# A change to a kernel

A Trainium2 kernel in Tile for eight cores. Each change is traced through the code before it is run; then its result is given, and at the end why.

## The inputs

From the reference program:

~~~python
D_MODEL = 1024
BATCH = 1
SEQ = 1024
DEPTH = 1
N_META = 16
EPS = 1e-6
MLA_HEADS = 8
Q_LORA_RANK = 384
KV_LORA_RANK = 256
QK_NOPE_DIM = 128
QK_ROPE_DIM = 64
V_HEAD_DIM = 128
MLA_WIDTH = MLA_HEADS * V_HEAD_DIM
ROPE_THETA = 10000.0
Q_BLOCK = 128
HGRN_KEY_DIM = 128
HGRN_HEADS = D_MODEL // HGRN_KEY_DIM
HGRN_VAL_DIM = D_MODEL // HGRN_HEADS
HGRN_K_WIDTH = HGRN_HEADS * HGRN_KEY_DIM
HGRN_V_WIDTH = HGRN_HEADS * HGRN_VAL_DIM
CHUNK = 64
SUB_CHUNK = 16
N_SUB = CHUNK // SUB_CHUNK
HGRN_PAD = CHUNK - N_META
D_FF = -(-8 * D_MODEL // (3 * 256)) * 256
IN_SIZES = [Q_LORA_RANK, KV_LORA_RANK, QK_ROPE_DIM,
            HGRN_K_WIDTH, HGRN_K_WIDTH, HGRN_K_WIDTH, HGRN_V_WIDTH, HGRN_V_WIDTH,
            D_MODEL, D_MODEL]
IN_WIDTH = int(sum(IN_SIZES))
IN_SPLIT = [int(v) for v in np.cumsum(IN_SIZES)[:-1]]
kernel_name = "hybrid_mla_hgrn2_gated_encoder"
_drawn_inputs = setup_float32
def setup_float32(seed: int = 0) -> dict:
    key = jax.random.key(0)
    ks = jax.random.split(key, 20)
    f32 = jnp.float32
    nrm = lambda k, shape, fan_in: jax.random.normal(k, shape, f32) * fan_in ** -0.5
    gain = lambda k, shape: 1.0 + 0.02 * jax.random.normal(k, shape, f32)
    return {
        "x": jax.random.normal(ks[0], (BATCH, SEQ, D_MODEL), f32),
        "meta_tokens": jax.random.normal(ks[1], (N_META, D_MODEL), f32),
        "g_mix_pre": gain(ks[2], (DEPTH, D_MODEL)),
        "w_in": nrm(ks[3], (DEPTH, D_MODEL, IN_WIDTH), D_MODEL),
        "g_cq": gain(ks[4], (DEPTH, Q_LORA_RANK)),
        "g_ckv": gain(ks[5], (DEPTH, KV_LORA_RANK)),
        "w_uq": nrm(ks[6], (DEPTH, Q_LORA_RANK, MLA_HEADS * (QK_NOPE_DIM + QK_ROPE_DIM)), Q_LORA_RANK),
        "w_ukv": nrm(ks[7], (DEPTH, KV_LORA_RANK, MLA_HEADS * (QK_NOPE_DIM + V_HEAD_DIM)), KV_LORA_RANK),
        "lb_logits": 0.1 * jax.random.normal(ks[8], (DEPTH + 1, 2, HGRN_K_WIDTH), f32),
        "g_hgrn": gain(ks[9], (DEPTH, HGRN_VAL_DIM)),
        "w_o": nrm(ks[10], (DEPTH, D_MODEL, D_MODEL), D_MODEL),
        "g_mix_post": gain(ks[11], (DEPTH, D_MODEL)),
        "g_ffn_pre": gain(ks[12], (DEPTH, D_MODEL)),
        "w_gate": nrm(ks[13], (DEPTH, D_MODEL, D_FF), D_MODEL),
        "w_up": nrm(ks[14], (DEPTH, D_MODEL, D_FF), D_MODEL),
        "w_down": nrm(ks[15], (DEPTH, D_FF, D_MODEL), D_FF),
        "g_ffn_post": gain(ks[16], (DEPTH, D_MODEL)),
    }
def setup_float32(seed=0):
    import zlib
    import numpy as np
    out = dict(_drawn_inputs(seed))
    spreads = {}
    factors = {'meta_tokens': 2.798,
     'g_cq': 8.0,
     'g_ckv': 8.0,
     'lb_logits': 22.475,
     'g_hgrn': 25.128,
     'g_mix_post': 3.428,
     'g_ffn_pre': 3.474,
     'g_ffn_post': 17.473}
    for name, (base, spread) in spreads.items():
        noise = np.random.default_rng([zlib.crc32(name.encode()), seed]).standard_normal(out[name].shape)
        drawn = base * np.exp(spread * noise) if base else spread * noise
        out[name] = __import__('jax').numpy.asarray(drawn.astype(out[name].dtype))
    for name, factor in factors.items():
        out[name] = (out[name] * factor).astype(out[name].dtype)
    return out
def setup_inputs():
    return {k: jnp.asarray(v).astype(jnp.bfloat16) for k, v in setup_float32(0).items()}
~~~

## The kernel

This version passes the check below. Parts that the changes do not touch are left out, as marked.

~~~python
import numpy as np
import concourse.bass as bass
from concourse import mybir
from concourse.kernels.custom_comms.mesh import (
    tile_mesh_allgather_device,
    tile_mesh_alltoall_device,
)
from concourse.libnrt import (
    PhysicalAddress,
    get_dma_mask_from_physical,
    logical_to_physical_core_id,
)
BF = mybir.dt.bfloat16
F32 = mybir.dt.float32
U8 = mybir.dt.uint8
HF = mybir.dt.float16
AF = mybir.ActivationFunctionType
OP = mybir.AluOpType
AX = mybir.AxisListType
GROUPS = [list(range(8))]
L, T, M = 1040, 1024, 16
D = 1024
DFF = 2816
EPS = 1e-6
NJ = 8
SCALE = 192.0 ** -0.5
ALL = ("core_a", "core_b", "hbm")
def input_shard_spec():
    return {"w_uq": (None, None, ALL), "w_ukv": (None, None, ALL), "lb_logits": (None, None, ALL)}
def _tables():
    inv = 10000.0 ** (-np.arange(0, 64, 2, dtype=np.float32) / 64)
    ang = np.arange(L, dtype=np.float32)[:, None] * inv[None, :].astype(np.float32)
    cos, sin = np.cos(ang).T, np.sin(ang).T
    return np.concatenate([cos, cos, -sin, sin], axis=0).astype(np.float32)
def _bytes(shape, dt):
    n = int(np.prod(shape[1:])) * {BF: 2, HF: 2, F32: 4, U8: 1}[dt]
    return (n + 31) // 32 * 32
class Region:
    def __init__(self, pool, base, limit, name):
        self.pool, self.off, self.end, self.name = pool, base, base + limit, name
    def __call__(self, name, shape, dt):
        n = _bytes(shape, dt)
        assert self.off + n <= self.end, (self.name, name, self.off + n - self.end)
        t = self.pool.tile(list(shape), dt, name=name, tag=name, offset=self.off)
        self.off += n
        return t
def kernel(tc, ins, outs):
    nc = tc.nc
    V, S, G, PE, SY = nc.vector, nc.scalar, nc.gpsimd, nc.tensor, nc.sync
# ... lines 50 to 63 left out
    mf = np.tile((same & (sidx <= tidx)).astype(np.uint8), (1, 4))
    mb = np.tile((same & (sidx >= tidx)).astype(np.uint8), (1, 4))
    mask_d = nc.inline_tensor(np.concatenate([mf, mb], axis=1), name="mask_tab")
    with tc.sbuf_pool(name="ar", bufs=1) as pool, tc.psum_pool(name="ps", bufs=1) as psp:
# ... lines 68 to 71 left out
        RE = Region(pool, E0, E_N, "E")
        RH = Region(pool, H0, H_N, "H")
        RR = Region(pool, R0, R_N, "R")
        RC = Region(pool, C0, 212800 - C0, "C")
        turn = {"big": 0, "sml": 0}
        def bank(name, shape, dt, b):
            return psp.tile(list(shape), dt, name=name, tag=name, offset=2048 * b)
        def big(name):
            turn["big"] += 1
            return bank(name, [128, 1024], F32, 2 * (turn["big"] % 3))
        def sml(name, shape, dt):
            turn["sml"] += 1
            return bank(name, shape, dt, 6 + turn["sml"] % 2)
        xt = [None] * NJ
        def load_x(eng, j, n):
            t = RE("x%d" % j, [128, n, 1024], BF)
            eng.dma_start(t[:], x[j * 128:(j + n) * 128, :].rearrange("(b p) d -> p b d", p=128))
            for i in range(n):
                xt[j + i] = t[:, i, :]
        ident = RC("ident", [128, 128], BF)
# ... lines 92 to 112 left out
        def load_head(s):
            SY.dma_start(wh[:, :, s * 128:(s + 1) * 128], w7[:, :, s, bass.ds(pid * 128, 128)])
# ... lines 115 to 149 left out
        def load_wg(k):
            wg[k] = pool.tile([128, DFF], BF, name="wg%d" % k, tag="wg%d" % k, offset=E0 + 2 * DFF * k)
            SY.dma_start(wg[k][:], wgs[:, k, :])
# ... lines 153 to 164 left out
        def after(b, a):
            tc.add_manual_dep(b.ins, a.ins.name, nosync, reason="order")
            return b
        def rstd(o, i, eps):
            p, n = o.shape[0], o.shape[1]
            V.tensor_scalar(o, i, eps, None, OP.add)
            G.tensor_tensor(o, o, mhalf[0:p, 0:n], OP.pow)
        junk = RH("junk", [128, 1024], BF)
        junkv = pool.tile([128, 1024], BF, name="junkv", tag="junkv", offset=RH.off + 8256)
# ... lines 174 to 180 left out
        tps = {}
        def nsq(idx, eng):
            src = tiles[idx][0]
            if eng is S:
                S.activation(junk[:], src, AF.Square, accum_out=ssx[:, idx:idx + 1])
            else:
                V.scalar_tensor_tensor(junkv[:], src, 1.0, src, OP.mult, OP.mult, accum_out=ssx[:, idx:idx + 1])
            G.tensor_scalar(rsx[:, idx:idx + 1], ssx[:, idx:idx + 1], D * EPS, None, OP.add)
            rs_last[0] = G.tensor_tensor(rsx[:, idx:idx + 1], rsx[:, idx:idx + 1], mhalf[:, 0:1], OP.pow)
        rs_last = [None]
        dum0 = bank("dum0", [128, 512], F32, 6)
        def spin(n):
            for _ in range(n):
                PE.matmul(dum0[:], ident[:], rst[:, 0:512], start=True, stop=True)
        def ntr(idx):
            src, np_, col = tiles[idx]
            dg = dg_[idx % 3]
            V.tensor_scalar(dg[:, 0:np_], identh[:, 0:np_], rsx[:, idx:idx + 1], 32.0, OP.mult, OP.mult)
            turn["big"] += 1
            b = 2 * (turn["big"] % 3)
            tp = [bank("tp%d_%d" % (idx, i), [128, 4, 128], F32, b + i) for i in range(2)]
            for k in range(8):
                PE.matmul(tp[k // 4][:, k % 4, 0:np_], src[:, k * 128:(k + 1) * 128], dg[:, 0:np_], start=True, stop=True)
            tps[idx] = tp
        def nev(idx, ks=7):
            src, np_, col = tiles[idx]
            tp = tps[idx]
            for k in range(ks, 8):
                S.activation(hnT[:, k, col:col + np_], tp[1][:, k - 4, 0:np_], AF.Copy, scale=gmix[:, k:k + 1])
            for i in range(2):
                n = 4 if i == 0 else ks - 4
                V.tensor_tensor(hnT[:, 4 * i:4 * i + n, col:col + np_], tp[i][:, 0:n, 0:np_],
                                gmb[:, 4 * i:4 * i + n, :].broadcast_to([128, n, np_]), OP.mult)
# ... lines 214 to 216 left out
        def lb_ops():
            V.tensor_tensor(lbd[:, 0:2], gmix[:, 8:10], gmix[:, 10:12], OP.subtract)
            V.tensor_tensor(lbd[:, 2:4], gmix[:, 10:12], gmix[:, 8:10], OP.subtract)
            S.activation(lb[:], lbd[:], AF.Sigmoid)
            V.tensor_scalar(noml[:], lb[:, 2:4], -1.0, None, OP.mult)
        def proj_m():
            pm = sml("pm", [128, 16], F32)
            for k in range(8):
                PE.matmul(pm[:], wh[:, k, 128:256], hnT[:, k, 0:M], start=(k == 0), stop=(k == 7))
            return lambda: S.activation(sg[0][:, 0:M], pm[:], AF.Sigmoid)
        sg_off = [RH.off, RH.off + 4160]
        sg = [RH("sg0", [128, L], F32), RH("sg1", [128, T], F32)]
# ... lines 229 to 231 left out
        def late(nm):
            o, shp = {"kq1": (wc_off, [128, T]), "th": (wc_off + 2048, [128, 8, 384]), "g1": (wc_off + 8192, [128, 8, 128])}[nm]
            return pool.tile(shp, BF, name="l_" + nm, tag="l_" + nm, offset=E0 + o)
        kk_ = [RR("k0", [128, L], BF), RR("k1", [128, T], BF)]
        qT = RR("qT", [128, T], BF)
        def proj_f(d, h):
            ps = sml("pf%d%d" % (d, h), [128, 512], F32)
            for k in range(8):
                PE.matmul(ps[:], wh[:, k, (1 + d) * 128:(2 + d) * 128], hnT[:, k, M + h * 512:M + (h + 1) * 512],
                          start=(k == 0), stop=(k == 7))
            o = (M if d == 0 else 0) + h * 512
            return lambda: S.activation(sg[d][:, o:o + 512], ps[:], AF.Sigmoid)
        ET = mybir.EngineType
        with tc.manual_schedule(engines={ET.PE, ET.Activation, ET.DVE, ET.Pool}):
# ... lines 246 to 291 left out
        for d in range(2):
            V.tensor_scalar(kk_[d][:], sg[d][:], noml[:, d:d + 1], lb[:, 2 + d:3 + d], OP.mult, OP.add)
        for d in range(2):
            ln_last = after(S.activation(sg[d][:], sg[d][:], AF.Ln, scale=lb[:, 2 + d:3 + d], bias=lb[:, d:d + 1]), sig_last)
        after(G.tensor_copy(wc[:, :, 704:736], wc[:, :, 672:704]), pow_last)
        after(G.tensor_copy(wc[:, :, 736:768], wc[:, :, 640:672]), pow_last)
        after(G.tensor_copy(wuq[:, :, 192:224], wuq[:, :, 160:192]), pow_last)
        after(G.tensor_copy(wuq[:, :, 224:256], wuq[:, :, 128:160]), pow_last)
        g2_ps = sml("g2_ps", [128, 14], BF)
        PE.transpose(g2_ps[:, 0:13], vec2[:, :], ident[0:13, 0:13])
        gc = RC("gc", [128, 5], F32)
        V.tensor_scalar(gc[:, 0:3], g2_ps[:, 0:3], float(384.0 ** 0.5), None, OP.mult)
# ... lines 304 to 329 left out
        for i in range(2):
            exp0 = after(S.activation(rsc[:, i, :], lnc[:, i, :], AF.Exp, scale=-0.5), ln_last)
        mine = RR("mine", [128, 6, 128], HF)
        cmz = RC("cmz", [128, 2, 128], HF)
        G.memset(cmz[:], 0.0)
        krT = RC("krT", [128, L], HF)
        for c in range(5):
            r = rsc[:, 0 if c < 3 else 1, :]
            V.scalar_tensor_tensor(mine[:, c, :], pcs[c][:, 0:128], gc[:, c:c + 1], r[:, 0:128], OP.mult, OP.mult)
            if c >= 3:
# ... lines 340 to 342 left out
        pkr = sml("pkr", [128, 144], F32)
        PE.matmul(pkr[:], foldT[:], rkp[:], start=True, stop=True)
        V.tensor_copy(mine[:, 5, :], pkr[:, 0:128])
        V.tensor_copy(krT[:, 0:16], pkr[:, 128:144])
        every = RR("every", [128, 8, 768], HF)
        tile_mesh_allgather_device(tc, every[:], mine[:].rearrange("p c t -> p (c t)"), "R p f -> S p R f", replica_groups=GROUPS)
        pq = big("pq")
        sq_ = late("kq1")
        for h in range(2):
            sl = slice(h * 512, (h + 1) * 512)
            for k in range(8):
                PE.matmul(pq[:, sl], wh[:, k, 0:128], hnT[:, k, M + h * 512:M + (h + 1) * 512], start=(k == 0), stop=(k == 7))
            after(S.activation(sq_[:, sl], pq[:, sl], AF.Tanh, scale=0.5), exp0)
            V.scalar_tensor_tensor(qT[:, sl], sq_[:, sl], 1.0, pq[:, sl], OP.add, OP.mult)
        vT = RR("vT", [128, 8, 128], BF)
        vm = RC("vm", [128, 128], BF)
        th = late("th")
        Gt = RC("Gt", [128, 8, 128], BF)
        tga = RC("tga", [128, 8, 128], BF)
        pvm = sml("pvm", [128, 128], F32)
        for k in range(8):
            PE.matmul(pvm[:], hnT[:, k, 0:128], wh[:, k, 384:512], start=(k == 0), stop=(k == 7))
        V.tensor_copy(vm[:], pvm[:])
        g1 = late("g1")
        def gates(jp):
            ps = big("pg%d" % jp)
            for jj in range(2):
                j = 2 * jp + jj
                p5 = ps[:, jj * 512:(jj + 1) * 512]
                for k in range(8):
                    PE.matmul(p5, hnT[:, k, M + 128 * j:M + 128 * (j + 1)], wh[:, k, 384:896],
                              start=(k == 0), stop=(k == 7))
            p3 = ps[:].rearrange("p (j c) -> p j c", j=2)
            sl = slice(2 * jp, 2 * jp + 2)
            S.activation(vT[:, sl, :], p3[:, :, 0:128], AF.Copy)
            after(S.activation(th[:, sl, :], p3[:, :, 128:512], AF.Tanh, scale=0.5), exp0)
            V.scalar_tensor_tensor(g1[:, sl, :], th[:, sl, 0:128], 1.0, p3[:, :, 128:256], OP.add, OP.mult)
        rst1 = rst[:, :]
        V.tensor_tensor_scan(b_[0][:], rst1, sg[0][:, M:L], 0.0, OP.mult, OP.add)
        V.tensor_tensor_scan(b_[1][:, ::-1], rst1, sg[1][:, ::-1], 0.0, OP.mult, OP.add)
        V.tensor_tensor_scan(bm[:], ones[:, 0:16], sg[0][:, 0:M], 0.0, OP.mult, OP.add)
        dm = RH("dm", [128, 16], F32)
        V.tensor_scalar(dm[:], bm[:], -1.0, bm[:, 15:16], OP.mult, OP.add)
        em = RH("em", [128, 16], BF)
        after(S.activation(em[:], dm[:], AF.Exp), exp0)
        ksm = RC("ksm", [128, 128], BF)
        G.memset(ksm[:], 0.0)
        V.tensor_tensor(ksm[:, 0:M], em[:], kk_[0][:, 0:M], OP.mult)
        dt_ = [pool.tile([128, T], F32, name="dt%d" % i, tag="dt%d" % i, offset=sg_off[i]) for i in range(2)]
        cnt = [0, 0]
        def dtmp():
            cnt[0] += 1
            return dt_[cnt[0] % 2]
        def etmp():
            cnt[1] += 1
            return et_[cnt[1] % 3]
        def v4(t):
            return t[:].rearrange("p (n b c) -> p n b c", b=4, c=32)
        def v3(t):
            return t[:].rearrange("p (m c) -> p m c", c=32)
        Asb, kstT, qI, Sbf = [], [], [], []
        Abuf = [RH("A%d" % d, [128, 8, 128], BF) for d in range(2)]
        ktbuf = [RH("kstT%d" % d, [128, 8, 128], BF) for d in range(2)]
        qibuf = [RH("qI%d" % d, [128, T], BF) for d in range(2)]
        shoff = {}
        def SH(nm, d):
            if nm not in shoff:
                shoff[nm] = RH.off
                RH.off += 2048
                assert RH.off <= RH.end
            return pool.tile([128, T], BF, name="%s%d" % (nm, d), tag="%s%d" % (nm, d), offset=shoff[nm])
        dec = []
        def hgrn_dir(d):
            b, k, q = b_[d], kk_[d], qT
            ko = M if d == 0 else 0
            kv = k[:, ko:ko + T]
            mid = 15 if d == 0 else 16
            end = 31 if d == 0 else 0
            order = [0, 1, 2, 3] if d == 0 else [3, 2, 1, 0]
            dr = dtmp()
            V.tensor_tensor(v3(dr), v3(b), v3(b)[:, :, mid:mid + 1].broadcast_to([128, 32, 32]), OP.subtract)
            e1, e2 = etmp(), etmp()
            after(S.activation(e1[:], dr[:], AF.Exp), exp0)
            after(S.activation(e2[:], dr[:], AF.Exp, scale=-1.0), exp0)
            qd = SH("qd", d)
            kd = SH("kd", d)
# ... lines 429 to 431 left out
            if d == 0:
                V.tensor_tensor(v4(dp)[:, :, 1:4, :], v4(b)[:, :, 1:4, :], v4(b)[:, :, 0:3, 31:32].broadcast_to([128, 8, 3, 32]), OP.subtract)
                V.tensor_copy(v4(dp)[:, :, 0, :], v4(b)[:, :, 0, :])
            else:
                V.tensor_tensor(v4(dp)[:, :, 0:3, :], v4(b)[:, :, 0:3, :], v4(b)[:, :, 1:4, 0:1].broadcast_to([128, 8, 3, 32]), OP.subtract)
                V.tensor_copy(v4(dp)[:, :, 3, :], v4(b)[:, :, 3, :])
            eP = etmp()
            after(S.activation(eP[:], dp[:], AF.Exp), exp0)
            Db = RH("Db%d" % d, [128, 8, 4], F32)
            after(S.activation(Db[:], v4(dp)[:, :, :, end], AF.Exp), exp0)
            qP = SH("qP", d)
            V.tensor_tensor(qP[:], eP[:], q[:], OP.mult)
            ds_ = dtmp()
            G.tensor_tensor(v3(ds_), v3(b)[:, :, end:end + 1].broadcast_to([128, 32, 32]), v3(b), OP.subtract)
            eS = etmp()
            after(S.activation(eS[:], ds_[:], AF.Exp), exp0)
            ks = SH("ks", d)
            V.tensor_tensor(ks[:], eS[:], kv, OP.mult)
            r0, r1, r2, r3 = order
            Nm = RH("Nm%d" % d, [128, 8, 4], F32)
            Mm = RH("Mm%d" % d, [128, 8, 4], F32)
            Km = RH("Km%d" % d, [128, 8, 4], F32)
            G.memset(Nm[:], 1.0)
            G.memset(Mm[:], 1.0)
            G.memset(Km[:], 1.0)
            G.tensor_copy(Nm[:, :, r1], Db[:, :, r0])
            G.tensor_tensor(Nm[:, :, r2], Db[:, :, r0], Db[:, :, r1], OP.mult)
            G.tensor_tensor(Nm[:, :, r3], Nm[:, :, r2], Db[:, :, r2], OP.mult)
            dc = RH("dec%d" % d, [128, 8], F32)
            G.tensor_tensor(dc[:], Nm[:, :, r3], Db[:, :, r3], OP.mult)
            dec.append(dc)
            G.tensor_copy(Mm[:, :, r2], Db[:, :, r3])
            G.tensor_tensor(Mm[:, :, r1], Db[:, :, r3], Db[:, :, r2], OP.mult)
            G.tensor_tensor(Mm[:, :, r0], Mm[:, :, r1], Db[:, :, r1], OP.mult)
            G.tensor_copy(Km[:, :, r0], Db[:, :, r1])
            G.tensor_copy(Km[:, :, r3], Db[:, :, r2])
            def mulb(eng, o, i, m):
                eng.tensor_tensor(v4(o), v4(i), m[:, :, :].unsqueeze(3).broadcast_to([128, 8, 4, 32]), OP.mult)
            kst = SH("kst", d)
            mulb(G, kst, ks, Mm)
            qi = qibuf[d]
            mulb(G, qi, qP, Nm)
            qI.append(qi)
            lo = slice(0, 2) if d == 0 else slice(2, 4)
            hi = slice(2, 4) if d == 0 else slice(0, 2)
            kq = SH("kq", d)
            V.tensor_tensor(v4(kq)[:, :, lo, :], v4(ks)[:, :, lo, :], Km[:, :, lo].unsqueeze(3).broadcast_to([128, 8, 2, 32]), OP.mult)
            V.tensor_tensor(v4(kq)[:, :, hi, :], v4(qP)[:, :, hi, :], Km[:, :, hi].unsqueeze(3).broadcast_to([128, 8, 2, 32]), OP.mult)
            A = Abuf[d]
            G.memset(A[:], 0.0)
            Asb.append(A)
            def mm(half):
                pl1 = sml("pl1_%d%d" % (d, half), [128, 4, 128], F32)
                pl2 = sml("pl2_%d%d" % (d, half), [128, 4, 64], F32)
                for n4 in range(4):
                    n = half * 4 + n4
                    c = slice(n * 128, (n + 1) * 128)
                    PE.matmul(pl1[:, n4, :], ks[:, c], qP[:, c], start=True, stop=True)
                for n4 in range(4):
                    n = half * 4 + n4
                    c = slice(n * 128, (n + 1) * 128)
                    hc = slice(n * 128 + 64, n * 128 + 128) if d == 0 else slice(n * 128, n * 128 + 64)
                    PE.matmul(pl2[:, n4, :], kq[:, c], kq[:, hc], start=True, stop=True)
                hs = slice(half * 4, half * 4 + 4)
                if d == 0:
                    S.copy(A[0:64, hs, 64:128], pl2[0:64, :, :])
                    S.copy(A[0:32, hs, 32:64], pl1[0:32, :, 32:64])
                    S.copy(A[64:96, hs, 96:128], pl1[64:96, :, 96:128])
                else:
                    S.copy(A[64:128, hs, 0:64], pl2[64:128, :, :])
                    S.copy(A[32:64, hs, 0:32], pl1[32:64, :, 0:32])
                    S.copy(A[96:128, hs, 64:96], pl1[96:128, :, 64:96])
                pd = sml("pd%d%d" % (d, half), [128, 4, 128], F32)
                for n4 in range(4):
                    n = half * 4 + n4
                    c = slice(n * 128, (n + 1) * 128)
                    PE.matmul(pd[:, n4, :], kd[:, c], qd[:, c], start=True, stop=True)
                V.copy_predicated(A[:, hs, :], masks[:, d * 512:(d + 1) * 512].rearrange("p (n c) -> p n c", n=4), pd[:])
            def kT():
                kt = ktbuf[d]
                tp = sml("ktp%d" % d, [128, 8, 128], BF)
                for n in range(8):
                    PE.transpose(tp[:, n, :], kst[:, n * 128:(n + 1) * 128], ident[:])
                S.copy(kt[:], tp[:])
                kstT.append(kt)
            return mm, kT
        gates(0)
        mm0, kT0 = hgrn_dir(0)
# ... lines 520 to 523 left out
        gates(2)
        mm1, kT1 = hgrn_dir(1)
        gates(3)
        tpm = sml("tpm", [128, 128], BF)
        PE.transpose(tpm[:], ksm[:], ident[:])
        kmT = RH("kmT", [128, 128], BF)
        V.tensor_copy(kmT[:], tpm[:])
        St = [[RC("St%d" % i, [128, 128], F32) for i in range(2)], [RR("Su%d" % i, [128, 128], F32) for i in range(2)]]
        PA, PB, PC = (2 * ((turn["big"] + i) % 3) for i in (1, 2, 3))
        Sbf = [RC("Sb%d" % d, [128, 8, 128], BF) for d in range(2)]
        qn = RR("qn", [128, T], HF)
        qr = RR("qr", [128, T], HF)
        rqp = RR("rqp", [128, T], HF)
        knT = RR("knT", [128, L], HF)
        vv = RC("vv", [128, 9, 130], BF)
        G.memset(vv[:, :, 128:130], 1.0)
        G.memset(vv[:, 8, 128:130], 0.0)
        G.memset(vv[0:M, 8, 128:130], 1.0)
        ghs = RC("ghs", [128, 128], BF)
        mx = RC("mx", [128, 8], F32)
        nb = RC("nb", [128, 8], F32)
# ... lines 545 to 547 left out
        def proj(name, w, k0, nk, b):
            ps = bank(name, [128, 1024], F32, b)
            for h in range(2):
                for k in range(nk):
                    mv = every[:, 4 * h:4 * h + 4, (k0 + k) * 128:(k0 + k + 1) * 128]
                    PE.matmul(ps[:, h * 512:(h + 1) * 512], w[k], mv, start=(k == 0), stop=(k == nk - 1))
            return ps
        def step(d, i):
            a = St[d]
            src = (lambda n: pu0[:, n, :]) if d == 0 else (lambda n: pu1[:, n, :])
            if i == 0:
                V.tensor_copy(a[0][:], src(7))
            else:
                n = i - 1 if d == 0 else 7 - i
                V.scalar_tensor_tensor(a[i % 2][:], a[(i + 1) % 2][:], dec[d][:, n:n + 1], src(n), OP.mult, OP.add)
            G.tensor_copy(Sbf[d][:, i if d == 0 else 6 - i, :], a[i % 2][:])
        man = tc.manual_schedule(engines={ET.PE, ET.Activation, ET.DVE, ET.Pool})
        man.__enter__()
        V.tensor_scalar(ghs[:], ghg[:], 0.25 * float(128.0 ** 0.5), None, OP.mult)
        pq2 = proj("pq2", [wuq[:, k, 128:256] for k in range(3)], 0, 3, PA)
        V.tensor_tensor(rqp[:], pq2[:], rq[:], OP.mult)
        pk = proj("pk", [wukv[:, k, 0:128] for k in range(2)], 3, 2, PB)
        S.copy(knT[:, M:L], pk[:])
        pu0 = bank("pu0", [128, 8, 128], F32, PC)
        PE.matmul(pu0[:, 7, :], kmT[:], vm[:], start=True, stop=True)
        for n in range(7):
            PE.matmul(pu0[:, n, :], kstT[0][:, n, :], vT[:, n, :], start=True, stop=True)
        step(0, 0)
        pq1 = proj("pq1", [wuq[:, k, 0:128] for k in range(3)], 0, 3, PA)
        mm1(0)
        step(0, 1)
        S.copy(qn[:], pq1[:])
        pqr = bank("pqr", [128, 1024], F32, PB)
        for h in range(2):
            PE.matmul(pqr[:, h * 512:(h + 1) * 512], foldT[:], rqp[:, h * 512:(h + 1) * 512], start=True, stop=True)
        mm1(1)
        step(0, 2)
        kT1()
        S.copy(qr[:, :], pqr[:])
        V.tensor_copy(krT[:, M:L].rearrange("p (r t) -> p r t", r=8), every[:, :, 640:768])
        step(0, 3)
        pv = bank("pv", [128, 1024], F32, PA)
        for n in range(8):
            for k in range(2):
                PE.matmul(pv[:, n * 128:(n + 1) * 128], every[:, n, 384 + k * 128:384 + (k + 1) * 128], wukv[:, k, 128:256],
                          start=(k == 0), stop=(k == 1))
        pkm = bank("pkm", [128, 512], F32, PB)
        pvs = bank("pvs", [128, 512], F32, PB + 1)
        for k in range(2):
            PE.matmul(pkm[:, 0:16], wukv[:, k, 0:128], cmz[:, k, 0:16], start=(k == 0), stop=(k == 1))
        for k in range(2):
            PE.matmul(pvs[:, 0:128], cmz[:, k, :], wukv[:, k, 128:256], start=(k == 0), stop=(k == 1))
        V.tensor_copy(knT[:, 0:M], pkm[:, 0:16])
        step(0, 4)
        pu1 = bank("pu1", [128, 8, 128], F32, 6)
        for n in range(7, 0, -1):
            PE.matmul(pu1[:, n, :], kstT[1][:, n, :], vT[:, n, :], start=True, stop=True)
        S.copy(vv[:, 0:8, 0:128], pv[:].rearrange("p (n c) -> p n c", n=8))
        step(1, 0)
        V.tensor_copy(vv[:, 8, 0:128], pvs[:, 0:128])
        step(0, 5)
        psm = pkm[:, 128:256].rearrange("p (j m) -> p j m", j=8)
        for j in range(8):
            c = slice(j * 128, (j + 1) * 128)
            PE.matmul(psm[:, j, :], qn[:, c], knT[:, 0:M], start=True, stop=False)
            PE.matmul(psm[:, j, :], qr[:, c], krT[:, 0:M], start=False, stop=True)
        step(1, 1)
        V.tensor_copy(sm_[:], psm)
        step(0, 6)
        V.tensor_reduce(mxm[:], sm_[:], AX.X, OP.max)
        step(1, 2)
        step(0, 7)
        V.scalar_tensor_tensor(g1[:], th[:, :, 256:384], 1.0, g1[:], OP.add, OP.mult)
        S.activation(tga[:], th[:, :, 128:256], AF.Identity, scale=0.5, bias=phalf[:])
        AT = Region(pool, E0 + 45056, E_N - 45056, "AT")
        Pb = [AT("P%d" % i, [128, 9 * 128], BF) for i in range(3)]
        for i in range(3):
            G.memset(Pb[i][:, L:], 0.0)
        Tb = [AT.off + 2304 * i for i in range(3)]
        mab = AT.off + 3 * 2304
        AT.off = mab + 2048
        osb = AT("osb", [128, 8, 128], BF)
        osq = RC("osq", [128, 8, 128], BF)
        rr = RC("rr", [128, 8, 128], BF)
        sso = RC("sso", [128, 8], F32)
        rso = RC("rso", [128, 8], F32)
        mixT = RC("mixT", [128, 8, 128], BF)
        sps, tqs, poms, PTs, mas = {}, {}, {}, {}, {}
        def recip(j):
            V.reciprocal(rsm[:, j:j + 1], poms[j][:, 128:129])
        def scores_parts(j):
            c = slice(j * 128, (j + 1) * 128)
            ps = bank("s_%d" % j, [128, 1024], F32, 2 * (j % 2))
            for h in range(2):
                kc = slice(M + h * 512, M + (h + 1) * 512)
                PE.matmul(ps[:, h * 512:(h + 1) * 512], qn[:, c], knT[:, kc], start=True, stop=False)
                PE.matmul(ps[:, h * 512:(h + 1) * 512], qr[:, c], krT[:, kc], start=False, stop=True)
            sps[j] = ps
            def rowmax():
                V.tensor_reduce(mx[:, j:j + 1], ps[:], AX.X, OP.max)
                if j >= 3:
                    recip(j - 3)
                V.tensor_scalar(nb[:, j:j + 1], mx[:, j:j + 1], mxm[:, j:j + 1], -SCALE, OP.max, OP.mult)
            return None, rowmax
        def scores(j):
            scores_parts(j)[1]()
        def exps(j):
            P = Pb[j % 3]
            S.activation(P[:, 0:T], sps[j][:], AF.Exp, scale=SCALE, bias=nb[:, j:j + 1])
            S.activation(P[:, T:L], sm_[:, j, :], AF.Exp, scale=SCALE, bias=nb[:, j:j + 1])
        def transp(j):
            P = Pb[j % 3]
            tq = bank("tq%d" % j, [128, 8, 128], BF, 4 + j % 2)
            pom = bank("pom%d" % j, [128, 512], F32, 6 + j % 2 if j < 7 else 0)
            mt = pom[:, 256:512].bitcast(BF).rearrange("p (n c) -> p n c", n=4)
            for n in range(9):
                PE.transpose(tq[:, n, :] if n < 5 else mt[:, n - 5, :], P[:, n * 128:(n + 1) * 128], ident[:])
            tqs[j], poms[j] = (tq, mt), pom
        def evac(j):
            tq, mt = tqs[j]
            PT = pool.tile([128, 9, 128], BF, name="PT%d" % j, tag="PT%d" % j, offset=Tb[j % 3])
            S.copy(PT[:, 0:5, :], tq[:, 0:5, :])
            V.tensor_copy(PT[:, 5:9, :], mt)
            PTs[j] = PT
        def pv_mm(j):
            po = poms[j][:, 0:130]
            for n in range(9):
                PE.matmul(po, PTs[j][:, n, :], vv[:, n, :], start=(n == 0), stop=(n == 8))
        def pv_v(j):
            if j >= 5:
                recip(j)
            ma = pool.tile([128, 128], BF, name="ma%d" % j, tag="ma%d" % j, offset=mab + 256 * j)
            V.scalar_tensor_tensor(ma[:], poms[j][:, 0:128], rsm[:, j:j + 1], tga[:, j, :], OP.mult, OP.mult)
            (V if j >= 6 else G).tensor_tensor(ma[:], ma[:], rr[:, j, :], OP.add)
            mas[j] = ma
        def hgrn_out(g):
            po_ = bank("po_%d" % g, [128, 4, 128], F32, 6 + g)
            for m in range(4):
                n = 4 * g + m
                c = slice(n * 128, (n + 1) * 128)
                o = po_[:, m, :]
                PE.matmul(o, Asb[0][:, n, :], vT[:, n, :], start=True, stop=False)
                PE.matmul(o, Asb[1][:, n, :], vT[:, n, :], start=False, stop=False)
                if n < 7:
                    PE.matmul(o, qI[1][:, c], Sbf[1][:, n, :], start=False, stop=False)
                PE.matmul(o, qI[0][:, c], Sbf[0][:, n, :], start=False, stop=True)
            S.copy(osb[:, 4 * g:4 * g + 4, :], po_[:])
        def hgrn_norm():
            G.tensor_tensor(osq[:], osb[:], osb[:], OP.mult)
            V.tensor_reduce(sso[:], osq[:], AX.X, OP.add)
            G.tensor_scalar(rso[:], sso[:], 4 * 128 * EPS, None, OP.add)
            G.tensor_tensor(rso[:], rso[:], mhalf[:], OP.pow)
            G.tensor_tensor(rr[:], osb[:], Gt[:], OP.mult)
            G.tensor_tensor(rr[:], rr[:], rso[:].unsqueeze(2).broadcast_to([128, 8, 128]), OP.mult)
        if 1:
            scores(0)
            exps(0)
            step(1, 3)
            step(1, 4)
            scores(1)
            step(1, 5)
            step(1, 6)
            exps(1)
            for g in range(2):
                hgrn_out(g)
            for j in range(8):
                S_mm, S_v = scores_parts(j + 2) if j < 6 else (None, None)
                transp(j)
                if j:
                    pv_mm(j - 1)
                if S_v:
                    S_v()
                evac(j)
                if j < 6:
                    exps(j + 2)
                if j == 1:
                    V.tensor_tensor(Gt[:], g1[:], ghs[:].unsqueeze(1).broadcast_to([128, 8, 128]), OP.mult)
                    hgrn_norm()
                if j:
                    pv_v(j - 1)
            ptm = bank("ptm", [128, 8, 128], BF, 1)
            dum = bank("dum", [128, 512], F32, 3)
            def warm_up(n, rhs):
                for _ in range(n):
                    PE.matmul(dum[:], ident[:], rhs, start=True, stop=True)
            for j in range(6):
                PE.transpose(ptm[:, j, :], mas[j][:], ident[:])
            pv_mm(7)
            pv_v(7)
            warm_up(3, wo[:, 0, 0:512])
            PE.transpose(ptm[:, 6, :], mas[6][:], ident[:])
            S.copy(mixT[:, 0:7, :], ptm[:, 0:7, :])
            pt7 = bank("pt7", [128, 128], BF, 2)
            PE.transpose(pt7[:], mas[7][:], ident[:])
            V.tensor_copy(mixT[:, 7, :], pt7[:])
            warm_up(6, wo[:, 0, 0:512])
            G.tensor_scalar(gpost[:], gpost[:], 32.0, None, OP.mult)
            G.tensor_scalar(gpost2[:], gpost2[:], 32.0, None, OP.mult)
        man.__exit__(None, None, None)
        mixR = RC("mixR", [128, 8, 128], BF)
        tile_mesh_alltoall_device(tc, mixR[:], mixT[:], replica_groups=GROUPS)
        wu = pool.tile([128, 8, DFF], BF, name="wu", tag="wu", offset=H0)
        wd = pool.tile([128, 22, 1024], BF, name="wd", tag="wd", offset=R0)
        wus = ins["w_up"][0].rearrange("(k p) c -> p k c", p=128)
        wds = ins["w_down"][0].rearrange("(k p) c -> p k c", p=128)
        fch = [(i * 512, min(512, DFF - i * 512)) for i in range(6)]
        for k in range(3, 8):
            load_wg(k)
        for k in range(0, 8, 2):
            SY.dma_start(wu[:, k:k + 2, :], wus[:, k:k + 2, :])
        G.tensor_copy(wd[:, 0:22, 0:1], mixR[:, 0, 0:22].unsqueeze(2))
        for k in range(0, 22, 4):
            e = min(22, k + 4)
            SY.dma_start(wd[:, k:e, :], wds[:, k:e, :])
        H2 = Region(pool, E0 + 45056, E_N - 45056, "H2")
        def j2(i):
            return pool.tile([128, 1024], BF, name="j2_%d" % i, tag="j2_%d" % i, offset=h2t_end)
        h2t_end = H2.off + 4096 + 2048 + 2048
        py = [bank("py%d" % h, [128, 512], F32, 2 + h) for h in range(2)]
        st = RC("st", [128, 12], F32)
        t1 = H2("t1", [128, 1024], F32)
        h2b = H2("h2b", [128, 1024], BF)
        h2T = H2("h2T", [128, 8, 128], BF)
        def stats(ps, o, jk, h):
            c = slice(h * 512, (h + 1) * 512)
            S.activation(jk[:, c], ps[h][:], AF.Square, accum_out=st[:, o + 1 + h:o + 2 + h])
            if h == 0:
                G.tensor_scalar(st[:, o + 1:o + 2], st[:, o + 1:o + 2], D * EPS, None, OP.add)
            else:
                G.tensor_tensor(st[:, o:o + 1], st[:, o + 1:o + 2], st[:, o + 2:o + 3], OP.add)
                G.tensor_tensor(st[:, o:o + 1], st[:, o:o + 1], mhalf[:, 0:1], OP.pow)
        jk0 = j2(0)
        HC = [slice(0, 512), slice(512, 1024)]
        pt = [bank("pt%d" % h, [128, 4, 128], BF, 6 + h) for h in range(2)]
        dum2 = bank("dum2", [128, 512], F32, 1)
        def warm_up2(n):
            for _ in range(n):
                PE.matmul(dum2[:], ident[:], wo[:, 0, 0:512], start=True, stop=True)
        man = tc.manual_schedule(engines={ET.PE, ET.Activation, ET.DVE, ET.Pool})
        man.__enter__()
        for h in range(2):
            for k in range(8):
                PE.matmul(py[h][:], mixR[:, k, :], wo[:, k, HC[h]], start=(k == 0), stop=(k == 7))
            stats(py, 0, jk0, h)
            V.tensor_tensor(t1[:, HC[h]], py[h][:], gpost[:, HC[h]], OP.mult)
        warm_up2(9)
        for h in range(2):
            V.scalar_tensor_tensor(h2b[:, HC[h]], t1[:, HC[h]], st[:, 0:1], hown[:, HC[h]], OP.mult, OP.add)
            for k in range(4 * h, 4 * h + 4):
                PE.transpose(pt[h][:, k - 4 * h, :], h2b[:, k * 128:(k + 1) * 128], ident[:])
            warm_up2(2)
        S.activation(j2(1)[:], h2b[:], AF.Square, accum_out=st[:, 5:6])
        for h in range(2):
            k = slice(4 * h, 4 * h + 4)
            V.tensor_tensor(h2T[:, k, :], pt[h][:], gffT[:, k].unsqueeze(2).broadcast_to([128, 4, 128]), OP.mult)
        G.tensor_scalar(st[:, 4:5], st[:, 5:6], D * EPS, None, OP.add)
        G.tensor_tensor(st[:, 4:5], st[:, 4:5], mhalf[:, 0:1], OP.pow)
        G.tensor_scalar(st[:, 4:5], st[:, 4:5], 32.0, None, OP.mult)
        V.scalar_tensor_tensor(t1[:], t1[:], st[:, 0:1], hown[:], OP.mult, OP.add)
        h2 = t1
        ffT = H2("ffT", [128, 22, 128], BF)
        ffs = {}
        def ff_T(i):
            fn = fch[i][1]
            nt = fn // 128
            ptf = sml("ptf%d" % i, [128, 4, 128], BF)
            for u in range(nt):
                PE.transpose(ptf[:, u, :], ffs[i][:, u * 128:(u + 1) * 128], ident[:])
            V.tensor_copy(ffT[:, 4 * i:4 * i + nt, :], ptf[:, 0:nt, :])
        for i, (f0, fn) in enumerate(fch):
            pgu = bank("pgu%d" % i, [128, 1024], F32, (4, 2)[i % 2])
            for k in range(8):
                PE.matmul(pgu[:, 0:fn], h2T[:, k, :], wg[k][:, f0:f0 + fn], start=(k == 0), stop=(k == 7))
            for k in range(8):
                PE.matmul(pgu[:, 512:512 + fn], h2T[:, k, :], wu[:, k, f0:f0 + fn], start=(k == 0), stop=(k == 7))
            sl = pool.tile([128, 512], BF, name="sil%d" % i, tag="sil%d" % i, offset=H2.off + 2048 * (i % 2))
            S.activation(sl[:, 0:fn], pgu[:, 0:fn], AF.Silu, scale=st[:, 4:5])
            ff = pool.tile([128, 512], BF, name="ff%d" % i, tag="ff%d" % i, offset=H2.off + 2048 * (i % 2) + 1024)
            V.scalar_tensor_tensor(ff[:, 0:fn], pgu[:, 512:512 + fn], st[:, 4:5], sl[:, 0:fn], OP.mult, OP.mult)
            ffs[i] = ff
            if i:
                ff_T(i - 1)
        acc = [bank("acc%d" % h, [128, 512], F32, h) for h in range(2)]
        jk2 = pool.tile([128, 1024], BF, name="jk2", tag="jk2", offset=E0 + 6144)
        t2 = pool.tile([128, 1024], F32, name="t2", tag="t2", offset=E0 + 2048)
# ... lines 833 to 839 left out
        NP = 4
        W = 1024 // NP
        ob = [pool.tile([128, W], BF, name="ob%d" % h, tag="ob%d" % h, offset=E0 + 8192 + 2 * W * h) for h in range(NP)]
        oall = [pool.tile([128, 8, W], BF, name="oall%d" % h, tag="oall%d" % h, offset=wo_off + 16 * W * h) for h in range(NP)]
        for h in range(NP):
            c = slice(h * W, (h + 1) * W)
            V.scalar_tensor_tensor(ob[h][:], t2[:, c], st[:, 8:9], h2[:, c], OP.mult, OP.add)
        man.__exit__(None, None, None)
        print("SBUF left", {r.name: r.end - r.off for r in (RE, RH, RR, RC, H2)})
        with tc.collective(replica_groups=GROUPS, shared_outs=[o[:] for o in oall], sems=NP) as cc:
            for arm in tc.SwitchCoreId([mybir.EngineType.Pool], n=128):
# ... lines 851 to 854 left out
                if r == 0:
                    cc.wait_entry_barrier(synchronizes=[o[:] for o in oall])
                    for h in range(NP):
                        cc.wait_inc(cc.sems[h], sum(m.bit_count() for m in masks_[1:]), acquire=[oall[h][:]])
                else:
                    pa = PhysicalAddress.from_phys(phys[0], node_id=arm.node_id_4)
                    for h in range(NP):
# ... lines 862 to 869 left out
~~~

## The check

Each version is built for the chip and then run in the instruction-level simulator with its race detector on. The run must end, and the outputs must be finite and agree with the reference within bounds. A version can fail by a data race, a semaphore race, a deadlock, NaN or inf, wrong values, a read of memory that it has not written, or a refusal by the build. The simulator fills memory that was never written with NaN and refuses most reads of bytes that still belong to an earlier tile. Tile gives a tile its slot at its first write; tiles of one tag take their slots in the order in which the code first writes them, while other ready work may be reordered; a deadlock over slots is found when the kernel is built.

## Change 1, to the kernel above

~~~diff
--- before.py
+++ after.py
@@ -466,11 +466,11 @@
             G.tensor_copy(Km[:, :, r0], Db[:, :, r1])
             G.tensor_copy(Km[:, :, r3], Db[:, :, r2])
             def mulb(eng, o, i, m):
-                eng.tensor_tensor(v4(o), v4(i), m[:, :, :].unsqueeze(3).broadcast_to([128, 8, 4, 32]), OP.mult)
+                return eng.tensor_tensor(v4(o), v4(i), m[:, :, :].unsqueeze(3).broadcast_to([128, 8, 4, 32]), OP.mult)
             kst = SH("kst", d)
-            mulb(G, kst, ks, Mm)
+            kst_i = mulb(G, kst, ks, Mm)
             qi = qibuf[d]
-            mulb(G, qi, qP, Nm)
+            after(mulb(G, qi, qP, Nm), kst_i)
             qI.append(qi)
             lo = slice(0, 2) if d == 0 else slice(2, 4)
             hi = slice(2, 4) if d == 0 else slice(0, 2)
@@ -568,29 +568,37 @@
         V.tensor_tensor(rqp[:], pq2[:], rq[:], OP.mult)
         pk = proj("pk", [wukv[:, k, 0:128] for k in range(2)], 3, 2, PB)
         S.copy(knT[:, M:L], pk[:])
+        kT1()
         pu0 = bank("pu0", [128, 8, 128], F32, PC)
         PE.matmul(pu0[:, 7, :], kmT[:], vm[:], start=True, stop=True)
         for n in range(7):
             PE.matmul(pu0[:, n, :], kstT[0][:, n, :], vT[:, n, :], start=True, stop=True)
-        step(0, 0)
+        for i in range(4):
+            step(0, i)
         pq1 = proj("pq1", [wuq[:, k, 0:128] for k in range(3)], 0, 3, PA)
+        S.copy(qn[:], pq1[:])
         mm1(0)
-        step(0, 1)
-        S.copy(qn[:], pq1[:])
+        step(0, 4)
+        step(0, 5)
         pqr = bank("pqr", [128, 1024], F32, PB)
         for h in range(2):
             PE.matmul(pqr[:, h * 512:(h + 1) * 512], foldT[:], rqp[:, h * 512:(h + 1) * 512], start=True, stop=True)
+        S.copy(qr[:, :], pqr[:])
+        pu1 = bank("pu1", [128, 8, 128], F32, PA)
+        for n in range(7, 0, -1):
+            PE.matmul(pu1[:, n, :], kstT[1][:, n, :], vT[:, n, :], start=True, stop=True)
+        step(0, 6)
+        V.tensor_copy(krT[:, M:L].rearrange("p (r t) -> p r t", r=8), every[:, :, 640:768])
+        step(0, 7)
+        step(1, 0)
         mm1(1)
-        step(0, 2)
-        kT1()
-        S.copy(qr[:, :], pqr[:])
-        V.tensor_copy(krT[:, M:L].rearrange("p (r t) -> p r t", r=8), every[:, :, 640:768])
-        step(0, 3)
-        pv = bank("pv", [128, 1024], F32, PA)
+        step(1, 1)
+        pv = bank("pv", [128, 1024], F32, PC)
         for n in range(8):
             for k in range(2):
                 PE.matmul(pv[:, n * 128:(n + 1) * 128], every[:, n, 384 + k * 128:384 + (k + 1) * 128], wukv[:, k, 128:256],
                           start=(k == 0), stop=(k == 1))
+        S.copy(vv[:, 0:8, 0:128], pv[:].rearrange("p (n c) -> p n c", n=8))
         pkm = bank("pkm", [128, 512], F32, PB)
         pvs = bank("pvs", [128, 512], F32, PB + 1)
         for k in range(2):
@@ -598,25 +606,17 @@
         for k in range(2):
             PE.matmul(pvs[:, 0:128], cmz[:, k, :], wukv[:, k, 128:256], start=(k == 0), stop=(k == 1))
         V.tensor_copy(knT[:, 0:M], pkm[:, 0:16])
-        step(0, 4)
-        pu1 = bank("pu1", [128, 8, 128], F32, 6)
-        for n in range(7, 0, -1):
-            PE.matmul(pu1[:, n, :], kstT[1][:, n, :], vT[:, n, :], start=True, stop=True)
-        S.copy(vv[:, 0:8, 0:128], pv[:].rearrange("p (n c) -> p n c", n=8))
-        step(1, 0)
+        step(1, 2)
         V.tensor_copy(vv[:, 8, 0:128], pvs[:, 0:128])
-        step(0, 5)
         psm = pkm[:, 128:256].rearrange("p (j m) -> p j m", j=8)
         for j in range(8):
             c = slice(j * 128, (j + 1) * 128)
             PE.matmul(psm[:, j, :], qn[:, c], knT[:, 0:M], start=True, stop=False)
             PE.matmul(psm[:, j, :], qr[:, c], krT[:, 0:M], start=False, stop=True)
-        step(1, 1)
+        step(1, 3)
         V.tensor_copy(sm_[:], psm)
-        step(0, 6)
+        step(1, 4)
         V.tensor_reduce(mxm[:], sm_[:], AX.X, OP.max)
-        step(1, 2)
-        step(0, 7)
         V.scalar_tensor_tensor(g1[:], th[:, :, 256:384], 1.0, g1[:], OP.add, OP.mult)
         S.activation(tga[:], th[:, :, 128:256], AF.Identity, scale=0.5, bias=phalf[:])
         AT = Region(pool, E0 + 45056, E_N - 45056, "AT")
@@ -637,7 +637,7 @@
             V.reciprocal(rsm[:, j:j + 1], poms[j][:, 128:129])
         def scores_parts(j):
             c = slice(j * 128, (j + 1) * 128)
-            ps = bank("s_%d" % j, [128, 1024], F32, 2 * (j % 2))
+            ps = bank("s_%d" % j, [128, 1024], F32, (PC, PB)[j % 2])
             for h in range(2):
                 kc = slice(M + h * 512, M + (h + 1) * 512)
                 PE.matmul(ps[:, h * 512:(h + 1) * 512], qn[:, c], knT[:, kc], start=True, stop=False)
@@ -657,8 +657,8 @@
             S.activation(P[:, T:L], sm_[:, j, :], AF.Exp, scale=SCALE, bias=nb[:, j:j + 1])
         def transp(j):
             P = Pb[j % 3]
-            tq = bank("tq%d" % j, [128, 8, 128], BF, 4 + j % 2)
-            pom = bank("pom%d" % j, [128, 512], F32, 6 + j % 2 if j < 7 else 0)
+            tq = bank("tq%d" % j, [128, 8, 128], BF, PA + j % 2)
+            pom = bank("pom%d" % j, [128, 512], F32, 6 + j % 2 if j < 7 else PC)
             mt = pom[:, 256:512].bitcast(BF).rearrange("p (n c) -> p n c", n=4)
             for n in range(9):
                 PE.transpose(tq[:, n, :] if n < 5 else mt[:, n - 5, :], P[:, n * 128:(n + 1) * 128], ident[:])
@@ -678,8 +678,9 @@
                 recip(j)
             ma = pool.tile([128, 128], BF, name="ma%d" % j, tag="ma%d" % j, offset=mab + 256 * j)
             V.scalar_tensor_tensor(ma[:], poms[j][:, 0:128], rsm[:, j:j + 1], tga[:, j, :], OP.mult, OP.mult)
-            (V if j >= 6 else G).tensor_tensor(ma[:], ma[:], rr[:, j, :], OP.add)
             mas[j] = ma
+        def mix(j):
+            (V if j >= 6 else G).tensor_tensor(mas[j][:], mas[j][:], rr[:, j, :], OP.add)
         def hgrn_out(g):
             po_ = bank("po_%d" % g, [128, 4, 128], F32, 6 + g)
             for m in range(4):
@@ -702,8 +703,6 @@
         if 1:
             scores(0)
             exps(0)
-            step(1, 3)
-            step(1, 4)
             scores(1)
             step(1, 5)
             step(1, 6)
@@ -717,16 +716,23 @@
                     pv_mm(j - 1)
                 if S_v:
                     S_v()
+                if j == 1:
+                    V.tensor_tensor(Gt[:], g1[:], ghs[:].unsqueeze(1).broadcast_to([128, 8, 128]), OP.mult)
+                if j == 2:
+                    hgrn_norm()
+                if j:
+                    pv_v(j - 1)
+                if j == 3:
+                    mix(0)
+                    mix(1)
+                if j >= 3:
+                    mix(j - 1)
                 evac(j)
                 if j < 6:
                     exps(j + 2)
-                if j == 1:
-                    V.tensor_tensor(Gt[:], g1[:], ghs[:].unsqueeze(1).broadcast_to([128, 8, 128]), OP.mult)
-                    hgrn_norm()
-                if j:
-                    pv_v(j - 1)
-            ptm = bank("ptm", [128, 8, 128], BF, 1)
-            dum = bank("dum", [128, 512], F32, 3)
+            ptm = bank("ptm", [128, 6, 128], BF, PC + 1)
+            pt6 = bank("pt6", [128, 128], BF, PB + 1)
+            dum = bank("dum", [128, 512], F32, PA)
             def warm_up(n, rhs):
                 for _ in range(n):
                     PE.matmul(dum[:], ident[:], rhs, start=True, stop=True)
@@ -734,10 +740,12 @@
                 PE.transpose(ptm[:, j, :], mas[j][:], ident[:])
             pv_mm(7)
             pv_v(7)
+            mix(7)
             warm_up(3, wo[:, 0, 0:512])
-            PE.transpose(ptm[:, 6, :], mas[6][:], ident[:])
-            S.copy(mixT[:, 0:7, :], ptm[:, 0:7, :])
-            pt7 = bank("pt7", [128, 128], BF, 2)
+            PE.transpose(pt6[:], mas[6][:], ident[:])
+            S.copy(mixT[:, 0:6, :], ptm[:])
+            S.copy(mixT[:, 6, :], pt6[:])
+            pt7 = bank("pt7", [128, 128], BF, PB)
             PE.transpose(pt7[:], mas[7][:], ident[:])
             V.tensor_copy(mixT[:, 7, :], pt7[:])
             warm_up(6, wo[:, 0, 0:512])
@@ -795,7 +803,7 @@
             V.scalar_tensor_tensor(h2b[:, HC[h]], t1[:, HC[h]], st[:, 0:1], hown[:, HC[h]], OP.mult, OP.add)
             for k in range(4 * h, 4 * h + 4):
                 PE.transpose(pt[h][:, k - 4 * h, :], h2b[:, k * 128:(k + 1) * 128], ident[:])
-            warm_up2(2)
+            warm_up2(1)
         S.activation(j2(1)[:], h2b[:], AF.Square, accum_out=st[:, 5:6])
         for h in range(2):
             k = slice(4 * h, 4 * h + 4)
~~~

### Trace

1. The hunks in order.
- `mulb` returns its instruction; a NoSync edge places the `qi` multiply after the `kst` multiply (Pool, both directions).
- `kT1()` moves before `pu0`. The steps are regrouped: `step(0, 0..3)`, then 4 and 5, then 6, 7 and `step(1, 0..4)`. `pu1` moves from banks 6-7 to PA, `pv` from PA to PC.
- `s_j` moves to (PC, PB), `tq` to PA and PA+1, `pom7` to PC.
- The `rr` add leaves `pv_v` and becomes `mix(j)`. `Gt` stays at j == 1, `hgrn_norm` goes to j == 2, and `pv_v` comes before `evac`.
- `ptm` shrinks to 6 blocks at PC+1; new `pt6` at PB+1; `dum` at PA; `pt7` at PB.
- `warm_up2(2)` becomes 1.

2. Can the new edge form a cycle? `after(mulb(G, qi, qP, Nm), kst_i)` joins two Pool instructions in code order. `kst` needs `ks`, `Mm` and the bytes of `kst0`; none of these comes from `qi`. For d=1 the slot of `kst1` waits for the reader of `kst0`, which is `kT0`. The call of `kT0` is in lines left out, but `kstT[0]` is used under the old code before `kT1` ran, so it was appended earlier. `kT0` does not read `qi1`. The edge points forward only, and `tensor_tensor` results already carry `.ins` for `after`, as with `G.tensor_copy`.

3. Does the early `kT1()` disturb list indices? `kt()` appends to `kstT`; index 0 was appended before this block, so `kstT[1]` is direction 1. `kst1` is written in `hgrn_dir(1)`, ahead of the block. `S.copy(kt[:], tp[:])` stands before the `pu1` matmuls that read `kstT[1]`. The `sml` calls here are still 7, so later parity for `ptf` is unchanged.

4. Banks 6 and 7 in this block: say `ktp1` in a; `mm1(0)` takes pl1 b, pl2 a, pd b; `mm1(1)` takes pl1 a, pl2 b, pd a. pd(0) on b needs the Scalar copies of pl1(0). pl2(1) on b needs `copy_predicated` of pd(0), which on Vector follows only `step(0, 0..3)`, and these need `pu0`, issued on PE before `mm1(0)`. No circle arises. `po_0` and `po_1` come after both.

5. Bank pair PA, in code order: `pq2` (read by `rqp` on Vector), `pq1` (read by `S.copy(qn...)`), `pu1`, `tq0`. `pu1` is written for n = 7..1. Its readers: `step(1, 0)` reads 7, `step(1, 3)` reads 4, `step(1, 6)` reads 1. Does `tq0` come too soon? `step(1, 6)` stands before `exps(1)`, `hgrn_out` and `transp(0)`, so the release precedes the first write of `tq0`. Column 0 of `pu1` is never written and never read.

6. Pair PB: `pk` (read by `S.copy(knT...)`), `pqr` (read by `S.copy(qr...)`), then `pkm` at PB and `pvs` at PB+1, then `s_1`. Last reads of the small tiles are `V.tensor_copy(sm_[:], psm)` and `vv[:, 8, 0:128]`, both before `scores(1)`. The `psm` groups each begin with `start=True` and finish before the next; as the Trainium skill's PSUM page says, that flag clears bits of the bank and not data, so finished groups stay intact.

7. Pair PC: `pu0` is written for n = 7, 0..6. `step(0, 0)` reads 7, `step(0, 4)` reads 3, `step(0, 7)` reads 6. `pv` at PC comes after `step(0, 7)` and `step(1, 0)` in code. Can PE, stuck at `pv`, block `step(0, 7)`? That step needs only `pu0` and `dec`. Vector's queue ahead of it holds `copy_predicated` of `mm1(0)` and the `krT` copy, whose producers are already issued. `step(1, 0)` waits on `pu1`, which PE issues before `mm1(1)`. `S.copy(vv...)` reads `pv` before `s_0` takes PC.

8. State chains: `a[i % 2]` alternates separately per direction; steps of direction 0 run 0..7 and of direction 1 run 0..6, each in sequence. `Sbf[0]` slots 0..7 and `Sbf[1]` slots 6..0 are all written before `hgrn_out`, whose largest n for direction 1 is 6. The regrouping drops and doubles nothing.

9. The loop, banks. j=0: `s_2` at PC; `exps(0)` and the first `rowmax` have read `s_0`. j=4: `s_6` at PC after `exps(4)` in j=2. `tq2` at PA reuses `tq0`, read by `evac(0)`. `pom2` in bank 6 at j=2: `pom0` is last read by `pv_v(0)` in j=1. `pom7` at PC in j=7: `exps(6)` read `s_6` in j=4. All uses close in code order.

10. Is `rsm` ready at the earlier `pv_v`? In j=1, `S_v` is `rowmax` of 3, which runs `recip(0)` after `pv_mm(0)`; `pv_v(0)` follows. In j=5, `rowmax` of 7 does `recip(4)`, then `pv_v(4)`. From 5 on, `pv_v` makes its own. `ma` tiles sit at mab + 256 j, 2048 bytes in all, ending where `osb` begins.

11. Is `rr` read before it is written? `hgrn_norm()` runs at j=2 and reads `osb` and the `Gt` written at j=1. `mix(0)`, `mix(1)`, `mix(2)` run at j=3, `mix(3)` at j=4, `mix(6)` at j=7, `mix(7)` after the loop. Each index appears once, after its `pv_v`. `mas[6]` and `mas[7]` use Vector, SBUF operands only. The transposes of 0..5 come after `mix(5)` at j=6. Moving the norm later leaves `osb` alive longer, but no later tile shown shares its bytes until `H2`, after the manual block.

12. Does `pv_v(j-1)` ahead of `evac(j)` on Vector deadlock? `pv_v(j-1)` waits for `pv_mm(j-1)`, which needs `evac(j-1)` from the preceding trip. PE's `transp(j)` ahead of it needs `exps(j)`, issued in trip j-2 or before the loop. At j=2, `tensor_reduce` of `osq` waits for Pool, which waits for the two `osb` copies issued on Scalar before the loop. `mix(6)` on Vector waits only for `rr`. Pool's `mix` waits for Vector's `ma`. Every wait goes backwards in code.

13. The tail. `ptm` [128, 6, 128] in bfloat16 is 1536 bytes in PC+1; `s_6`, which held that bank, was read in j=4. `pt6` at PB+1 and `pt7` at PB follow `s_7`, read by `exps(7)` in j=5. `dum` at PA follows `tq6`, read by `evac(6)`. `S.copy(mixT[:, 0:6, :], ptm[:])`, the `pt6` copy into index 6 and the `pt7` copy into 7 fill all eight blocks. Could tag `pt6` collide with `bank("pt%d" % h...)`? There h is 0 or 1, so the tags are `pt0` and `pt1`. Output dtypes match the bfloat16 inputs and every run is even, as the PSUM page asks of 2-byte transposes.

14. `warm_up2(1)` drops one dummy matmul per half; nothing reads `dum2`. The later fixed banks are taken after the manual block, when every PA, PB and PC tile has had its last access in code.

15. Weighing: no step left an open fault; the left-out lines matter only for `kT0`, settled by the old use of `kstT[0]`. The riskiest new access is `pu1` in PA, since `tq0` takes that bank; `step(1, 6)` ahead of `transp(0)` closes it. Next is `rr` in `mix`, closed by `hgrn_norm()` at j=2 before `mix(0)` at j=3. The forecast is that the version passes.

Verdict before the run: it passes the check (chance of passing: 90 in 100).

### Result

The version passed the check.

## Why change 1 passed

A near version read memory that it had not written, or went out of bounds:

~~~text
concourse.bass_interp.WorkerFailure: Worker process crashed during simulation: 1 (exit code 1), 2 (exit code 1), 3 (exit code 1), 4 (exit code 1), 5 (exit code 1), 6 (exit code 1), 7 (exit code 1), 8 (exit code 1)
Worker 1 raised RuntimeError: Attempt to read data for sbuf tensor rr_1010 (id: 135) accessed memory that's uninitialized
(The other workers' errors are in this exception's `raised`, and on stderr.)
~~~

From that version to this one:

~~~diff
--- before.py
+++ after.py
@@ -679,6 +679,7 @@
             ma = pool.tile([128, 128], BF, name="ma%d" % j, tag="ma%d" % j, offset=mab + 256 * j)
             V.scalar_tensor_tensor(ma[:], poms[j][:, 0:128], rsm[:, j:j + 1], tga[:, j, :], OP.mult, OP.mult)
-            (V if j >= 6 else G).tensor_tensor(ma[:], ma[:], rr[:, j, :], OP.add)
             mas[j] = ma
+        def mix(j):
+            (V if j >= 6 else G).tensor_tensor(mas[j][:], mas[j][:], rr[:, j, :], OP.add)
         def hgrn_out(g):
             po_ = bank("po_%d" % g, [128, 4, 128], F32, 6 + g)
@@ -722,4 +723,9 @@
                 if j:
                     pv_v(j - 1)
+                if j == 3:
+                    mix(0)
+                    mix(1)
+                if j >= 3:
+                    mix(j - 1)
                 evac(j)
                 if j < 6:
@@ -735,4 +741,5 @@
             pv_mm(7)
             pv_v(7)
+            mix(7)
             warm_up(3, wo[:, 0, 0:512])
             PE.transpose(pt6[:], mas[6][:], ident[:])
~~~

The place that could most easily have broken is the read of `rr`. The change delays `hgrn_norm()` from j == 1 to j == 2, and `pv_v(j - 1)` now stands ahead of `evac(j)`. `rr` is first written by `G.tensor_tensor(rr[:], osb[:], Gt[:], OP.mult)` inside `hgrn_norm()`.

In the near version the add of `rr[:, j, :]` still stood inside `pv_v`. So `pv_v(0)`, called at j == 1, issued on Pool a read of `rr[:, 0, :]` one trip before any write of `rr`. The message names the tensor, "sbuf tensor rr_1010 ... uninitialized", but not the reader; `pv_v(0)` holds the only read of `rr` that stands ahead of that write in code order.

The passing version moves the add into `mix`. The first calls, `mix(0)` and `mix(1)`, stand under `if j == 3:`, after `hgrn_norm()` at j == 2. `mix(2)` to `mix(6)` follow at j = 3 to 7, and `mix(7)` after the loop.

The deciding rule comes from the check as stated and from the message: most reads of bytes not yet written are refused, so for such a read the write must come first, here in code order. Dependency tracking can only wait for a write that comes earlier in the code. Before the change, `hgrn_norm()` and `pv_v(0)` were both in trip j == 1, in that order. What a chip would read there is not run.

The trace in hindsight. Step 11 decided it: norm at j=2, first `mix` at j=3; step 15 ranked this second, behind `pu1`.

Four steps have false words. Step 3 writes `kt()` where the function is `kT()`; `kt` is the tile inside it. Step 4: copy_predicated of pd(0) "follows only `step(0, 0..3)`"; Vector's printed queue in that block also holds the `ghs` multiply and the `rqp` multiply before those steps. Step 12: `mix(6)` "waits only for `rr`"; it also reads `mas[6]`, written by `pv_v(6)`. Step 7: `step(0, 7)` "needs only `pu0` and `dec`"; it also reads the state that `step(0, 6)` wrote, earlier on the same Vector queue. None of these changes the finding.

Steps 2 and 3 inferred, from the old use of `kstT[0]`, a `kT0` call in lines left out. The pass settles, for the simulator, the doubts over slot cycles and bank reuse.

To carry over. When a producer call is moved to a later loop trip and a consumer helper to an earlier place, list for each trip the first read inside that helper and check that the producer's first write comes before it in code order.
